# A change to a kernel

A Trainium2 kernel in raw Bass. Each change is traced through the code before it is run; then its result is given, and at the end why.

## The inputs

From the reference program:

~~~python
D_MODEL = 4096
BATCH = 1
SEQ = 256
DEPTH = 1
CHUNK = 64
Q_BLOCK = 128
HEAD_DIM = 128
ATTN_WIDTH = D_MODEL // 2
ATTN_HEADS = ATTN_WIDTH // HEAD_DIM
RNN_WIDTH = D_MODEL // 2
RNN_BLOCKS = 16
RNN_BLOCK_DIM = RNN_WIDTH // RNN_BLOCKS
CONV_W = 4
RG_C = 8.0
N_BRANCH = 2
EPS = 1e-6
IN_SPLITS = (ATTN_WIDTH, ATTN_WIDTH, ATTN_WIDTH, ATTN_WIDTH, ATTN_HEADS, RNN_WIDTH, RNN_WIDTH)
IN_COLS = sum(IN_SPLITS)
kernel_name = "hybrid_fox_rglru_gated_merge"
_drawn_inputs = setup_inputs
def setup_inputs(seed: int = 0) -> dict:
    key = jax.random.key(seed)
    ks = jax.random.split(key, 24)
    D = D_MODEL
    f32 = jnp.float32
    nrm = lambda k, shape, s: jax.random.normal(k, shape, f32) * s
    x = nrm(ks[0], (BATCH, SEQ, D), 1.0)
    c = nrm(ks[1], (BATCH, D), 1.0)
    w_ada = nrm(ks[2], (D, 3 * D), 0.5 * D ** -0.5)
    b_ada = nrm(ks[3], (3 * D,), 0.02)
    norm_w = 1.0 + nrm(ks[4], (D,), 0.02)
    w_in = nrm(ks[5], (D, IN_COLS), D ** -0.5)
    b_f = 3.0 + nrm(ks[6], (ATTN_HEADS,), 0.5)
    q_norm_w = 1.0 + nrm(ks[7], (HEAD_DIM,), 0.02)
    k_norm_w = 1.0 + nrm(ks[8], (HEAD_DIM,), 0.02)
    conv_w = nrm(ks[9], (CONV_W, RNN_WIDTH), CONV_W ** -0.5)
    conv_b = nrm(ks[10], (RNN_WIDTH,), 0.02)
    w_rg_a = nrm(ks[11], (RNN_BLOCKS, RNN_BLOCK_DIM, RNN_BLOCK_DIM), RNN_BLOCK_DIM ** -0.5)
    b_rg_a = nrm(ks[12], (RNN_WIDTH,), 0.02)
    w_rg_x = nrm(ks[13], (RNN_BLOCKS, RNN_BLOCK_DIM, RNN_BLOCK_DIM), RNN_BLOCK_DIM ** -0.5)
    b_rg_x = nrm(ks[14], (RNN_WIDTH,), 0.02)
    a_base = jax.random.uniform(ks[15], (RNN_WIDTH,), f32, 0.9, 0.999)
    sig_l = a_base ** (1.0 / RG_C)
    lru_lambda = jnp.log(sig_l) - jnp.log1p(-sig_l)
    w_br_attn = nrm(ks[16], (ATTN_WIDTH, D), ATTN_WIDTH ** -0.5)
    w_br_rnn = nrm(ks[17], (RNN_WIDTH, D), RNN_WIDTH ** -0.5)
    w_gate = nrm(ks[18], (D, N_BRANCH * D), D ** -0.5)
    b_gate = nrm(ks[19], (N_BRANCH * D,), 0.02)
    w_out = nrm(ks[20], (D, D), D ** -0.5)
    return {"x": x, "c": c, "w_ada": w_ada, "b_ada": b_ada, "norm_w": norm_w,
            "w_in": w_in, "b_f": b_f, "q_norm_w": q_norm_w, "k_norm_w": k_norm_w,
            "conv_w": conv_w, "conv_b": conv_b, "w_rg_a": w_rg_a, "b_rg_a": b_rg_a,
            "w_rg_x": w_rg_x, "b_rg_x": b_rg_x, "lru_lambda": lru_lambda,
            "w_br_attn": w_br_attn, "w_br_rnn": w_br_rnn, "w_gate": w_gate,
            "b_gate": b_gate, "w_out": w_out}
def setup_inputs(seed=0):
    import zlib
    import numpy as np
    out = dict(_drawn_inputs(seed))
    spreads = {}
    factors = {'b_ada': 3.884,
     'norm_w': 8.0,
     'b_f': 6.715,
     'q_norm_w': 8.0,
     'k_norm_w': 8.0,
     'conv_b': 6.569,
     'w_rg_a': 2.871,
     'b_rg_a': 64.0,
     'b_rg_x': 41.322,
     'b_gate': 21.846}
    for name, (base, spread) in spreads.items():
        noise = np.random.default_rng([zlib.crc32(name.encode()), seed]).standard_normal(out[name].shape)
        drawn = base * np.exp(spread * noise) if base else spread * noise
        out[name] = __import__('jax').numpy.asarray(drawn.astype(out[name].dtype))
    for name, factor in factors.items():
        out[name] = (out[name] * factor).astype(out[name].dtype)
    return out
~~~

## The kernel

This version passes the check below. Parts that the changes do not touch are left out, as marked.

~~~python
from contextlib import ExitStack
import concourse.bass as bass
from concourse import mybir
F32 = mybir.dt.float32
F32R = mybir.dt.float32r
ALU = mybir.AluOpType
ACT = mybir.ActivationFunctionType
AX = mybir.AxisListType
P = 128
D = 4096
SEQ = 256
NT = SEQ // P
KT = D // P
HEADS = 16
WIDTH = HEADS * P
BLOCKS = WIDTH // P
TAPS = 4
EPS = 1e-6
CW = 512
UK = 2
BPJ = CW // P
LAND = 4
PARTS = 2
ACCS = 2
CH = D // CW
GU = D // (UK * P)
RU = WIDTH // (UK * P)
XR_COL = 4 * WIDTH + HEADS
K_BLK, V_BLK, ZA_BLK, XR_BLK, ZR_BLK = 16, 32, 48, 64, 80
GROUPS = 8
ADA_T = D // P
KPG = KT // GROUPS
FIRST_SLOTS = 16
FIRST_ACC = 3
FIRST_BY_PE = (9, 17)
WARM = 28
RING = 3
ADA_NUM, ADA_DEN = 4, 5
READY = 9
WIDE = (1, 2, 3, 4, 5, 7)
LOG1P_TERMS = 7
RES_TILES = ADA_T
RES_SLOTS = 4
def ada_slot(i):
    return i * ADA_DEN // ADA_NUM
def ada_done(a):
    return a + 1 - sum(1 for p in FIRST_BY_PE if p <= a) + (a >= ADA_T - 1)
def ada_use(i):
    return max(min(i + 1, 3), ada_slot(i) - 1)
def group_last(g):
    return ada_use(g * ADA_T - 1)
def wave_plan(main=16, aux=8, least=3):
    avail = [0] + [group_last(g) + READY for g in range(1, GROUPS)]
    done, u, out = [0] * (main + aux), 0, []
    while min(done) < GU:
        top = 2 * sum(1 for a in avail if a <= u)
        m = max(((top - done[j], -j) for j in range(main) if done[j] < top), default=None)
        a = max(((top - done[j], -j) for j in range(main, main + aux) if done[j] < top), default=None)
        if m and (m[0] >= min(least, top) or top == GU or not a):
            j = -m[1]
        elif a:
            j = -a[1]
        else:
            u += 1
            continue
        out.append((j, done[j], top))
        u += top - done[j]
        done[j] = top
    return out
PLAN = wave_plan()
ENDING = [j for j, _, k1 in PLAN if k1 == GU]
KINDS = [("za", ZA_BLK, 3 * WIDTH), ("q", 0, 0), ("k", K_BLK, WIDTH), ("v", V_BLK, 2 * WIDTH),
         ("zr", ZR_BLK, XR_COL + WIDTH), ("xr", XR_BLK, XR_COL)]
COLUMNS = {}
# ... lines 75 to 77 left out
JOBS = []
UNITS = []
def add_job(kind, index, units, k0):
    JOBS.append((kind, index, len(UNITS), units, k0))
    for i in range(units):
        UNITS.append((len(JOBS) - 1, k0 + i))
for job, k0, k1 in PLAN:
    add_job("w", (job, k0 == 0, k1 == GU), k1 - k0, k0)
N_A = len(UNITS)
# ... lines 87 to 89 left out
N_R = len(UNITS)
# ... lines 91 to 93 left out
N_O = len(UNITS)
for cc in range(CH):
    add_job("out", cc, GU, 0)
N_ALL = len(UNITS)
N_W_JOBS = len(PLAN)
def last_unit(j):
    return JOBS[j][2] + JOBS[j][3] - 1
FREED = []
by_act = by_dve = 0
for kind, index, *_ in JOBS:
    if kind == "w" and index[1]:
        by_act += 1
        FREED.append(("act", by_act))
    else:
        by_dve += 1
        FREED.append(("dve", by_dve))
FINAL = {}
# ... lines 111 to 113 left out
def is_silu(j):
    kind, index, *_ = JOBS[j]
    return kind == "w" and index[2] and COLUMNS[index[0]][0] in ("za", "zr")
EMPTY_AT, SILU_AT = {}, {}
for j in range(len(JOBS)):
# ... lines 119 to 122 left out
N_F = group_last(GROUPS - 1) + READY + 1
STATS_AT, n_stats, stat_u = {}, 0, 0
for what, blk0 in (("q", 0), ("k", K_BLK)):
    for i in range(4):
        stat_u = max(stat_u, last_unit(FINAL[what, i]) + 3)
        for b in range(BPJ):
            for t in range(NT):
# ... lines 130 to 132 left out
N_RQK = stat_u + 1
N_HEAD = max(N_RQK + 4, last_unit(FINAL["v", 3]) + 3)
HEAD_STEPS = ("turn", "score", "probs", "value", "y")
PE_ORDER = ("score", "value", "y", "probs", "turn")
ACT_ORDER = ("turn", "probs", "score", "y")
DVE_ORDER = ("score", "probs", "value", "y")
HEADS_AT = {}
# ... lines 140 to 142 left out
N_HEADS_END = max(HEADS_AT)
FROW_AT = {}
for h in range(HEADS):
    FROW_AT.setdefault(N_F + 26 if h < 2 else N_HEAD + (h - 1) * 5 // 2 + 4, []).append(h)
assert N_HEADS_END + 2 <= N_A + GU
RG_EVERY = 10
RSUM_AT = [N_R + (q + 1) * 2 * (GU + RU) for q in range(CH // 2)]
RG_START = [N_HEADS_END + 3 + RG_EVERY * n for n in range(BLOCKS)]
assert RG_START[-1] + RG_EVERY + 10 <= N_R + 5
MT_AT = {N_O - RU + 1 + 2 * k: k for k in range(CH)}
RES_AT = {}
# ... lines 154 to 156 left out
class Steps:
    def __init__(self, eng, sem):
        self.eng, self.sem, self.n = eng, sem, 0
        self.last = None
    def did(self, instruction, sem=None, value=None):
        if sem is None:
            self.n += 1
            instruction.then_inc(self.sem, 1)
            self.last = (self.sem, self.n)
        else:
            instruction.then_inc(sem, 1)
            self.last = (sem, value)
    def sync(self):
        if self.last is not None:
            self.eng.wait_ge(*self.last)
def build(nc, x, c, w_ada, b_ada, norm_w, w_in, b_f, q_norm_w, k_norm_w, conv_w, conv_b,
# ... lines 173 to 175 left out
    with ctx:
        top = [(nc.sbuf_base + 31) // 32 * 32]
        def region(nbytes):
            at = top[0]
            top[0] += (nbytes + 31) // 32 * 32
            assert top[0] <= nc.sbuf_usable_end
            return at
        def at(name, shape, dt, offset):
            return nc.alloc_sbuf_tensor_at(name, shape, dt, offset=offset)
        def psum(name, shape):
            return ctx.enter_context(nc.psum_tensor(name, shape, F32))
        def sem(name):
            return ctx.enter_context(nc.semaphore(name))
        K = 1024
# ... lines 190 to 202 left out
        ada_first = at("ada_first", [P, FIRST_SLOTS, 2, CW], F32, blk(32))
# ... lines 204 to 223 left out
        cvec = at("cvec", [P, ADA_T], F32, region(128))
# ... lines 225 to 236 left out
        acc_hi = {g: at(f"acc_hi{g}", [P, 2, CW], F32R, r_hi + (g + 2) * 4 * K if g + 2 < GROUPS else r_scr + 8 * K)
                  for g in WIDE}
        wf = at("wf", [P, KT, HEADS], F32, r_scr)
        wf_parts = at("wf_parts", [P, KT, 3, HEADS], F32R, r_scr + 2 * K)
# ... lines 241 to 278 left out
        landed = [sem(f"landed{i}") for i in range(LAND)]
        ada_first_in = [sem(f"ada_first_in{i}") for i in range(FIRST_SLOTS)]
        ada_in = [sem(f"ada_in{i}") for i in range(RING)]
        hi_rdy, hi_used = sem("hi_rdy"), sem("hi_used")
        split_done, unit_done = sem("split_done"), sem("unit_done")
        acc_free, acc_copied = sem("acc_free"), sem("acc_copied")
        ada_used, ada_by_pe, dve_step = sem("ada_used"), sem("ada_by_pe"), sem("dve_step")
        c_in, small_in, bf_in = sem("c_in"), sem("small_in"), sem("bf_in")
        x_in = [sem(f"x_in{t}") for t in range(NT)]
        silu_c = sem("silu_c")
# ... lines 289 to 291 left out
        xs_rdy, xt_t, xt_rdy = sem("xs_rdy"), sem("xt_t"), sem("xt_rdy")
        colsum, mod_rdy, h_rnd, h_rdy = sem("colsum"), sem("mod_rdy"), sem("h_rnd"), sem("h_rdy")
        sums_hi, sums_lo, modc_rdy = sem("sums_hi"), sem("sums_lo"), sem("modc_rdy")
        first_modc, first_mod = sem("first_modc"), sem("first_mod")
# ... lines 296 to 325 left out
        w_ba_v, w_br_v = rows(w_br_attn), rows(w_br_rnn)
        ada_v = w_ada.rearrange("(p t) (s n) -> p t s n", t=ADA_T, s=3)
        x_v = x.rearrange("b (t p) n -> p (b t) n", p=P)
        y_v = y.rearrange("b (t p) n -> p (b t) n", p=P)
        def weights(n):
            j, k = UNITS[n]
            kind, index = JOBS[j][:2]
            src, col = {"w": (w_in_v, 0), "ga": (w_gate_v, 0), "gr": (w_gate_v, D), "ba": (w_ba_v, 0),
                        "br": (w_br_v, 0), "out": (w_out_v, 0)}[kind]
            col += COLUMNS[index[0]][3] if kind == "w" else index * CW
            return src[:, k * UK:(k + 1) * UK, col:col + CW]
        mt_ps = ps_t[:].rearrange("p a b c d -> p (a b) c d")
        f_dram = nc.dram_tensor("f_dram", (HEADS, SEQ), F32).ap()
        block = ctx.enter_context(nc.Block())
        @block.gpsimd
        def _(pool):
# ... lines 342 to 347 left out
            pool.affine_select(out=mask[:], in_=mask[:], compare_op=ALU.is_ge, fill=-1e30,
                               base=0, pattern=[[-1, P]], channel_multiplier=1).then_inc(consts, 1)
            pool.wait_ge(ada_used, ada_done(GROUPS * ADA_T - 1))
            pool.memset(wf_parts[:, :, 1].bitcast(F32), 0.0).then_inc(f_zero, 1)
            pool.wait_ge(f_cols, 1)
            for h in range(HEADS):
                pool.wait_ge(f_row_in[h % 2], h // 2 * 16 + 16)
                if h:
                    pool.wait_ge(masked, h)
                pool.tensor_scalar(f_diff[:, 0], f_row[:, h % 2, 0:P], f_col[:, 0, h:h + 1], None, ALU.subtract
                                   ).then_inc(fh_rdy, 1)
                pool.tensor_scalar(f_diff[:, 1:3].rearrange("p a s -> p (a s)"), f_row[:, h % 2], f_col[:, 1, h:h + 1],
                                   None, ALU.subtract).then_inc(fh_rdy, 1)
                pool.wait_ge(fh_rdy, h * 3 + 2)
                pool.tensor_tensor(f_diff[:, 0:3:2], f_diff[:, 0:3:2], mask[:].unsqueeze(1).to_broadcast([P, 2, P]),
                                   ALU.subtract).then_inc(fh_rdy, 1)
        @block.sync
        def _(sp_):
            def load(n):
                if n >= LAND:
                    sp_.wait_ge(split_done, n - LAND + 1)
                sp_.dma_start(land[:, n % LAND], weights(n)).then_inc(landed[n % LAND], 16)
            def load_ada(a):
                src = ada_v[:, a % ADA_T, 0:2, a // ADA_T * CW:(a // ADA_T + 1) * CW]
                if a < ADA_T:
                    if a - FIRST_SLOTS in FIRST_BY_PE:
                        sp_.wait_ge(ada_by_pe, FIRST_BY_PE.index(a - FIRST_SLOTS) + 1)
                    elif a >= FIRST_SLOTS:
                        sp_.wait_ge(ada_used, ada_done(a - FIRST_SLOTS))
                    sp_.dma_start(ada_first[:, a % FIRST_SLOTS], src).then_inc(ada_first_in[a % FIRST_SLOTS], 16)
                else:
                    b = a - ADA_T
                    if b >= RING:
                        sp_.wait_ge(ada_used, ada_done(a - RING))
                    sp_.dma_start(ada_ring[:, b % RING], src).then_inc(ada_in[b % RING], 16)
            sp_.dma_start(cvec[:], c.rearrange("b (p t) -> (b p) t", t=ADA_T)).then_inc(c_in, 16)
            for t in range(NT):
                sp_.dma_start(x_full[:, t, :], x_v[:, t, :]).then_inc(x_in[t], 16)
            for a in range(ADA_T):
                load_ada(a)
            ada_at = {}
            for i in range((GROUPS - 1) * ADA_T):
                ada_at.setdefault(ada_slot(i), []).append(ADA_T + i)
            b_gate_v = b_gate.rearrange("(a n) -> a n", a=1)
            b_ada_v = b_ada.rearrange("(a n) -> a n", a=1)
            for n in range(N_ALL):
                load(n)
                for a in ada_at.get(n, []):
                    load_ada(a)
                if n == N_F:
                    sp_.wait_ge(ada_used, ada_done(GROUPS * ADA_T - 1))
                    sp_.dma_start(wf[:], w_in_v[:, :, 4 * WIDTH:XR_COL]).then_inc(wf_in, 16)
                if n == N_F + 22:
                    sp_.wait_ge(f_sum, 1)
                    sp_.dma_start(f_dram, ff[:]).then_inc(f_kept, 16)
                for h in FROW_AT.get(n, []):
                    if h >= 2:
                        sp_.wait_ge(fh_rdy, (h - 1) * 3)
                    else:
                        sp_.wait_ge(f_kept, 16)
                    sp_.dma_start(f_row[:, h % 2], f_dram[h:h + 1, :].to_broadcast([P, SEQ])).then_inc(f_row_in[h % 2], 16)
                for b in range(BLOCKS):
                    if n == RG_START[b] + 6:
                        if b == 0:
                            sp_.wait_ge(scored, HEADS)
                        else:
                            sp_.wait_ge(rg_done, b)
                        sp_.dma_start(wrg[:, 0], w_rg_a[b]).then_inc(wrg_in, 16)
                        sp_.dma_start(wrg[:, 1], w_rg_x[b]).then_inc(wrg_in, 16)
                if N_A <= n < N_O:
                    g, u = divmod(n - N_A, GU + RU)
                    if u == (GU if g == 0 else 6):
                        if g == 0:
                            sp_.wait_ge(scored, HEADS)
                        elif g <= CH:
                            sp_.wait_ge(acc_free, FREED[N_W_JOBS + 2 * g - 1][1])
                        else:
                            sp_.wait_ge(gate_used, g - CH)
                        for t in range(NT):
# ... lines 427 to 460 left out
        @block.scalar
        def _(act):
            def hi(n):
                act.wait_ge(landed[n % LAND], n // LAND * 16 + 16)
                if n >= PARTS:
                    act.wait_ge(hi_used, n - PARTS + 1)
                    act.wait_ge(split_done, n - PARTS + 1)
                act.activation(w_hi[:, n % PARTS], land[:, n % LAND], ACT.Copy).then_inc(hi_rdy, 1)
            def scale_x(i):
                for t in range(NT):
                    part = x_full[:, t, i * 1024:(i + 1) * 1024]
                    act.activation(part, part, ACT.Copy, scale=rstd[:, t:t + 1]).then_inc(xs_rdy, 1)
            def take_xt(i):
                act.wait_ge(xt_t, i + 1)
                act.activation(xt[:, 2 * i:2 * i + 2], turned_bank(i), ACT.Copy).then_inc(xt_rdy, 1)
            def round_sums(g):
                if g == GROUPS - 1:
                    act.wait_ge(ada_used, ada_done(GROUPS * ADA_T - 1))
                else:
                    act.wait_ge(ada_used, ada_done((g + 1) * ADA_T - 1))
                act.activation(acc_hi[g][:], acc[:, g], ACT.Copy).then_inc(sums_hi, 1)
            def mod_tiles(g, kks):
                act.wait_ge(modc_rdy, g)
                if g == 1:
                    act.wait_ge(xt_rdy, KT // 2)
                for kk in kks:
                    part = xt[:, g * KPG + kk].rearrange("p t d -> p (t d)")
                    act.activation(part, part, ACT.Identity, bias=modc[:, 0, kk:kk + 1], scale=modc[:, 1, kk:kk + 1]
                                   ).then_inc(mod_rdy, 1)
            def round_h(g):
                act.wait_ge(mod_rdy, g * KPG)
                part = slice(g * KPG, (g + 1) * KPG)
                act.activation(h_hi[:, part], xt[:, part], ACT.Copy).then_inc(h_rnd, 1)
            def round_first(k):
                act.activation(h_hi[:, k].rearrange("p t d -> p (t d)"), xt[:, k].rearrange("p t d -> p (t d)"),
                               ACT.Identity, bias=modc[:, 0, k:k + 1], scale=modc[:, 1, k:k + 1]).then_inc(h_rnd, 1)
            def mod_first(k):
                part = xt[:, k].rearrange("p t d -> p (t d)")
                act.activation(part, part, ACT.Identity, bias=modc[:, 0, k:k + 1], scale=modc[:, 1, k:k + 1]
                               ).then_inc(first_mod, 1)
            one = lambda v: v.rearrange("(a b) -> a b", b=P)
            act.dma_start(raw1[0:64, :], one(b_ada)[0:64, :]).then_inc(small_in, 16)
            act.dma_start(raw1[64:96, :], one(norm_w)).then_inc(small_in, 16)
            act.dma_start(raw1[96:97, :], one(q_norm_w)).then_inc(small_in, 16)
            act.dma_start(raw1[97:98, :], one(k_norm_w)).then_inc(small_in, 16)
            act.wait_ge(c_in, 16)
            act.activation(csig[:], cvec[:], ACT.Sigmoid).then_inc(c_sig, 1)
            act.dma_start(raw2[0:64, :], conv_w.rearrange("t (a b) -> (t a) b", b=P)).then_inc(small_in, 16)
            act.dma_start(raw2[64:80, :], one(conv_b)).then_inc(small_in, 16)
            act.dma_start(raw2[80:96, :], one(b_rg_a)).then_inc(small_in, 16)
            act.dma_start(raw2[96:112, :], one(b_rg_x)).then_inc(small_in, 16)
            act.dma_start(raw2[112:128, :], one(lru_lambda)).then_inc(small_in, 16)
            act.dma_start(bf_col[:], b_f.rearrange("(a b) -> a b", b=1)).then_inc(bf_in, 16)
            act.wait_ge(consts, 3)
            act.activation(ones_r[:], ones[:], ACT.Copy).then_inc(ones_rdy, 1)
            for t in range(NT):
                act.wait_ge(x_in[t], 16)
                if t:
                    act.wait_ge(ss_rdy, t)
                act.activation(x_sq[:], x_full[:, t], ACT.Square, accum_out=mx[:, t:t + 1]).then_inc(ss_rdy, 1)
            act.wait_ge(ms_rdy, 1)
            act.activation(mx[:], mx[:], ACT.Sqrt).then_inc(rt_rdy, 1)
            act.wait_ge(rstd_rdy, 1)
# ... lines 524 to 585 left out
                    act.wait_ge(m2_rdy, n + 1)
                    act.activation(bx[:], bx[:], ACT.Sqrt, scale=2.0).then_inc(mult_rdy, 1)
                if off == RG_EVERY + 7:
                    act.wait_ge(hh_rdy, n + 1)
                    act.activation(yr_hi[:, n].rearrange("p t d -> p (t d)"), hh[:], ACT.Copy).then_inc(yr_h, 1)
            def mt_round(k):
                act.wait_ge(mt_t, k + 1)
                act.activation(h_hi[:, k * BPJ:(k + 1) * BPJ], mt_ps, ACT.Copy).then_inc(mt_h, 1)
            n_stat = n_silu = 0
            for n in range(PARTS, N_ALL):
                hi(n)
                j = UNITS[n - PARTS][0]
                if n - PARTS == last_unit(j) and FREED[j][0] == "act":
                    act.wait_ge(unit_done, n - PARTS + 1)
                    b0 = COLUMNS[JOBS[j][1][0]][2]
                    act.activation(store[:, b0:b0 + BPJ].rearrange("p b t d -> p t b d"),
                                   ps_acc[:, j % ACCS].rearrange("p t (b d) -> p t b d", d=P), ACT.Copy
                                   ).then_inc(acc_copied, 1)
                for g in range(1, GROUPS):
                    if n == group_last(g) + 1 and g in WIDE:
                        round_sums(g)
                    if n == group_last(g) + 4:
                        mod_tiles(g, range(KPG // 2))
                    if n == group_last(g) + 5:
                        mod_tiles(g, range(KPG // 2, KPG))
                    if n == group_last(g) + 6:
                        round_h(g)
                if n == N_F + 2:
                    act.wait_ge(wf_in, 16)
                    act.activation(wf_parts[:, :, 0], wf[:], ACT.Copy).then_inc(wf_hi, 1)
                if n == N_F + 7:
                    act.wait_ge(f_done, 1)
                    act.activation(f_more[:], bank4[2 * HEADS:3 * HEADS, 0:SEQ], ACT.Copy).then_inc(f_shift, 1)
                if n == N_F + 8:
                    act.wait_ge(lf_in, 1)
                    act.activation(lt[:, 1], lt[:, 0], ACT.Exp, scale=-1.0).then_inc(lf_e, 1)
                    act.wait_ge(sp_in, 1)
                    act.activation(spt[:, 1], spt[:, 0], ACT.Exp, scale=-1.0).then_inc(sp_e, 1)
                for jq, b, t in STATS_AT.get(n, []):
                    act.wait_ge(acc_free, FREED[jq][1])
                    if n_stat:
                        act.wait_ge(stat, n_stat)
                    else:
                        act.wait_ge(f_sum, 1)
                    act.activation(junk[:], store[:, b, t], ACT.Square, accum_out=rqk[:, b, t:t + 1]
                                   ).then_inc(stat, 1)
# ... lines 632 to 653 left out
                        act.activation(gate[:], gate[:], ACT.Sigmoid).then_inc(gate_rdy, 1)
                if n + 2 in RSUM_AT:
                    q = RSUM_AT.index(n + 2)
                    act.wait_ge(res_used, (q + 1) * RES_TILES)
                    if q:
                        act.wait_ge(rsum, q)
                    act.activation(racc_hi[:], racc[:], ACT.Copy).then_inc(racc_h, 1)
                if n - 2 in MT_AT:
                    mt_round(MT_AT[n - 2])
        @block.vector
        def _(dve):
            st = Steps(dve, dve_step)
            def lo(n):
                dve.wait_ge(hi_rdy, n + 1)
                if n >= PARTS:
                    dve.wait_ge(unit_done, n - PARTS + 1)
                dve.tensor_tensor(w_lo[:, n % PARTS], land[:, n % LAND], w_hi[:, n % PARTS].bitcast(F32),
                                  ALU.subtract).then_inc(split_done, 1)
            def ada(a):
                g, t = divmod(a, ADA_T)
                flat = acc[:, g or FIRST_ACC].rearrange("p s n -> p (s n)")
                if g == 0:
                    dve.wait_ge(ada_first_in[t % FIRST_SLOTS], t // FIRST_SLOTS * 16 + 16)
                    src = ada_first[:, t % FIRST_SLOTS].rearrange("p s n -> p (s n)")
                else:
                    b = a - ADA_T
                    dve.wait_ge(ada_in[b % RING], b // RING * 16 + 16)
                    src = ada_ring[:, b % RING].rearrange("p s n -> p (s n)")
                if a == ADA_T - 1:
                    dve.wait_ge(ada_used, ada_done(a) - 2)
                    for part in (slice(0, CW // 2), slice(CW // 2, CW)):
                        sums = acc[:, FIRST_ACC, :, part]
                        dve.scalar_tensor_tensor(sums, ada_first[:, t % FIRST_SLOTS, :, part], cvec[:, t:t + 1], sums,
                                                 ALU.mult, ALU.add).then_inc(ada_used, 1)
                    return
                if t == 0:
                    ins = dve.tensor_scalar(flat, src, cvec[:, 0:1], None, ALU.mult)
                else:
                    dve.wait_ge(ada_used, ada_done(a) - 1)
                    ins = dve.scalar_tensor_tensor(flat, src, cvec[:, t:t + 1], flat, ALU.mult, ALU.add)
                ins.then_inc(ada_used, 1)
            def mod_columns(k0, k1, bank, sums, *signal):
                if k0 < KPG:
                    found = bank[:].rearrange("p (s k n) -> p s k n", s=2, k=2)[:, :, :, 0]
                else:
                    found = bank[:, 0:2 * KPG].rearrange("p (s k) -> p s k", s=2)
                dve.wait_ge(colsum, sums)
                part = slice(k0 % KPG, k0 % KPG + k1 - k0)
                bias = cols[:, 0:2 * KT].rearrange("p (s k) -> p s k", s=2)
                if k0 // KPG in WIDE:
                    turned_sums = acc[:, k0 // KPG]
                    for i, rows in enumerate((ps_c, ps_d)):
                        st.did(dve.transpose(turned_sums[:, i], rows[:]))
                    st.sync()
                    for q in range(P // 32):
                        own = slice(q * 32, q * 32 + 32)
                        found = turned_sums[own].rearrange("p s (k b) -> p s k b", k=KPG)[:, :, :, q * 32]
                        st.did(dve.tensor_tensor(modc[own, :, part], found, bias[own, :, k0:k1], ALU.add))
                else:
                    st.did(dve.tensor_tensor(modc[:, :, part], found, bias[:, :, k0:k1], ALU.add))
                st.sync()
                st.did(dve.scalar_tensor_tensor(modc[:, 1, part], modc[:, 1, part], 1.0,
                                                cols[:, 2 * KT + k0:2 * KT + k1], ALU.add, ALU.mult), *signal)
            def mod_tile(k):
                part = xt[:, k].rearrange("p t d -> p (t d)")
                kk = k % KPG
                return dve.tensor_scalar(part, part, modc[:, 1, kk:kk + 1], modc[:, 0, kk:kk + 1], ALU.mult, ALU.add)
            def mod_group(g):
                if g > 1:
                    dve.wait_ge(mod_rdy, (g - 1) * KPG)
                else:
                    dve.wait_ge(h_rdy, 3)
                mod_columns(g * KPG, (g + 1) * KPG, ps_c, g + 2, modc_rdy, g)
            def low_sums(g):
                dve.wait_ge(sums_hi, WIDE.index(g) + 1)
                dve.tensor_tensor(acc_lo[:, g], acc[:, g], acc_hi[g][:].bitcast(F32), ALU.subtract).then_inc(sums_lo, 1)
            def low_part(k0, k1):
                dve.tensor_tensor(h_lo[:, k0:k1], xt[:, k0:k1], h_hi[:, k0:k1].bitcast(F32), ALU.subtract
                                  ).then_inc(h_rdy, 1)
            def low_tiles(g):
                dve.wait_ge(h_rnd, g + 4)
                dve.wait_ge(mod_rdy, g * KPG)
                low_part(g * KPG, (g + 1) * KPG)
            def log1p_ratio(t):
                st.did(dve.tensor_scalar(t(2), t(1), 2.0, None, ALU.add))
                st.sync()
                st.did(dve.reciprocal(t(2), t(2)))
            def log1p_square(t):
                st.sync()
                st.did(dve.tensor_tensor(t(3), t(1), t(2), ALU.mult))
                st.sync()
                st.did(dve.tensor_tensor(t(4), t(3), t(3), ALU.mult))
                st.sync()
                st.did(dve.tensor_scalar(t(2), t(4), 1.0 / (2 * LOG1P_TERMS + 1), None, ALU.mult))
            def log1p_terms(t, top, low):
                for k in range(top, low - 1, -1):
                    st.sync()
                    st.did(dve.scalar_tensor_tensor(t(2), t(2), 1.0 / (2 * k + 1), t(4), ALU.add, ALU.mult))
            def log1p_end(t):
                st.sync()
                st.did(dve.scalar_tensor_tensor(t(2), t(2), 1.0, t(3), ALU.add, ALU.mult))
            dve.wait_ge(c_in, 16)
            dve.wait_ge(c_sig, 1)
            st.did(dve.tensor_tensor(cvec[:], cvec[:], csig[:], ALU.mult), silu_c, 1)
            st.sync()
            def params():
                dve.wait_ge(cols_t, 1)
                st.did(dve.tensor_copy(cols[:, 0:98], bank4[:, 0:98]))
                dve.wait_ge(cols_t, 2)
                st.did(dve.tensor_copy(prm[:], bank5[:, 0:P]))
                st.sync()
                st.did(dve.scalar_tensor_tensor(cols[:, 98:99], cols[:, 96:97], float(P) ** -0.5,
                                                cols[:, 97:98], ALU.mult, ALU.mult), cols_rdy, 1)
                st.did(dve.scalar_tensor_tensor(spt[:, 0], prm[:, 112:128], -1.0, prm[:, 112:128], ALU.mult,
                                                ALU.max), sp_in, 1)
            def softplus(off):
                part = lambda k: spt[:, k]
# ... lines 771 to 778 left out
                if off == 3:
                    log1p_end(part)
                    st.did(dve.tensor_scalar(spt[:, 5], prm[:, 112:128], -1.0, 0.0, ALU.mult, ALU.max))
                    st.sync()
                    st.did(dve.scalar_tensor_tensor(spt[:, 5], spt[:, 2], 2.0, spt[:, 5], ALU.mult, ALU.add))
                    st.sync()
                    st.did(dve.tensor_scalar(sp[:, 0], spt[:, 5], 8.0, None, ALU.mult))
                    st.did(dve.tensor_scalar(sp[:, 1], spt[:, 5], -8.0, None, ALU.mult))
            for a in range(ADA_T):
                if a not in FIRST_BY_PE:
                    ada(a)
# ... lines 790 to 797 left out
            dve.wait_ge(xt_rdy, KT // 2)
            mod_columns(0, KPG // 2, ps_c, 1, first_modc, 1)
            mod_columns(KPG // 2, KPG, ps_d, 2, first_modc, 2)
            lo(0)
            for k in range(KPG // 2):
                dve.wait_ge(h_rnd, k + 1)
                st.did(mod_tile(k))
                st.sync()
                low_part(k, k + 1)
            lo(1)
            dve.wait_ge(h_rnd, KPG)
            dve.wait_ge(first_mod, KPG // 2)
            low_part(KPG // 2, KPG)
            def empty(j):
                kind, index, *_ = JOBS[j]
# ... lines 813 to 847 left out
            def silu_mul(j):
                b0 = COLUMNS[JOBS[j][1][0]][2]
                part = store[:, b0:b0 + BPJ]
                dve.tensor_tensor(part, ps_acc[:, j % ACCS].rearrange("p t (b d) -> p b t d", d=P), part,
                                  ALU.mult).then_inc(acc_free, 1)
            def f_step(off):
                part = lambda k: lt[:, k]
                if off == 7:
# ... lines 856 to 859 left out
                    st.sync()
                    st.did(dve.scalar_tensor_tensor(lt[:, 0], lt[:, 5], -1.0, lt[:, 5], ALU.mult, ALU.max), lf_in, 1)
                if off == 10:
                    dve.wait_ge(lf_e, 1)
# ... lines 864 to 872 left out
                if off == 15:
                    log1p_end(part)
                    st.did(dve.tensor_scalar(lt[:, 5], lt[:, 5], 0.0, None, ALU.min))
                    st.sync()
                    st.did(dve.scalar_tensor_tensor(lt[:, 5], lt[:, 2], -2.0, lt[:, 5], ALU.mult, ALU.add))
# ... lines 878 to 884 left out
            def head_pre(h):
                if h:
                    dve.wait_ge(turned, h)
                qk = store[:, 0:2 * HEADS].rearrange("p (s b) t d -> p s b t d", s=2)
                r = rqk[:].rearrange("p (s b) t -> p s b t", s=2)
                for s in range(2):
                    dve.tensor_tensor(qn[:, s], qk[:, s, h], r[:, s, h].unsqueeze(2).to_broadcast([P, NT, P]),
                                      ALU.mult).then_inc(qn_rdy, 1)
            def head_step(step, h):
                if step == "score":
# ... lines 895 to 898 left out
                    if h:
                        dve.wait_ge(pr_rdy, h * 2)
                    dve.tensor_reduce(mx[:, 0:1], ps_s[:, 0], AX.X, ALU.max, negate=True).then_inc(mx_rdy, 1)
                    dve.tensor_reduce(mx[:, 1:2], ps_s[:, 1:3], AX.XY, ALU.max, negate=True).then_inc(mx_rdy, 1)
                if step == "probs":
                    dve.wait_ge(pr_rdy, 2 * h + 2)
# ... lines 905 to 917 left out
            def rg_step(off, n):
                if off == 7:
                    dve.wait_ge(tap0, n + 1)
                    for back in range(1, TAPS):
                        tap = n + 16 * (TAPS - 1 - back)
                        st.did(dve.scalar_tensor_tensor(
                            xc[:, back:], rt[n % 2][:, 0:2].rearrange("p a b -> p (a b)")[:, :SEQ - back],
                            prm[:, tap:tap + 1], xc[:, back:], ALU.mult, ALU.add),
                            *((xc_rdy, n + 1) if back == TAPS - 1 else ()))
                        st.sync()
                if off == RG_EVERY + 2:
# ... lines 929 to 932 left out
                if off == RG_EVERY + 3:
                    st.sync()
                    dve.scalar_tensor_tensor(bx[:], th[:], 1.3e-35, bx[:], ALU.max, ALU.mult
                                             ).then_inc(m2_rdy, 1)
                if off == RG_EVERY + 5:
# ... lines 938 to 953 left out
            def res_sum(q, t):
                i = q * RES_TILES + t
                dve.wait_ge(res_in[i % RES_SLOTS], i // RES_SLOTS * 16 + 16)
                src = res_land[:, i % RES_SLOTS]
                if t == 0:
                    if q:
                        dve.wait_ge(rsum, q)
                    else:
                        dve.wait_ge(yr_rdy, BLOCKS)
                    ins = dve.tensor_scalar(racc[:], src, cvec[:, 0:1], None, ALU.mult)
                else:
                    dve.wait_ge(res_used, i)
                    ins = dve.scalar_tensor_tensor(racc[:], src, cvec[:, t:t + 1], racc[:], ALU.mult, ALU.add)
                ins.then_inc(res_used, 1)
            def mt_lo(k):
                dve.wait_ge(mt_h, k + 1)
                dve.tensor_tensor(h_lo[:, k * BPJ:(k + 1) * BPJ], mt_ps,
                                  h_hi[:, k * BPJ:(k + 1) * BPJ].bitcast(F32), ALU.subtract).then_inc(mt_rdy, 1)
            ada_at = {}
            for i in range((GROUPS - 1) * ADA_T):
                ada_at.setdefault(ada_use(i), []).append(ADA_T + i)
            n_silu = 0
            for n in range(N_ALL):
                soon = [j for j in EMPTY_AT.get(n, []) if j + 1 < len(JOBS) and JOBS[j + 1][3] <= 2]
                for j in soon:
                    empty(j)
                if n >= PARTS:
                    lo(n)
                for j in EMPTY_AT.get(n, []):
                    if j not in soon:
                        empty(j)
                if n in SILU_AT:
                    n_silu += 1
                    dve.wait_ge(z_sig, n_silu)
                    silu_mul(SILU_AT[n])
                for g in range(1, GROUPS):
                    if n == group_last(g) + 1 and g in WIDE:
                        low_sums(g)
                    if n == group_last(g) + 3:
                        mod_group(g)
                    if n == group_last(g) + 7:
                        low_tiles(g)
                for a in ada_at.get(n, []):
                    ada(a)
                if n == N_F + 3:
                    dve.wait_ge(wf_hi, 1)
                    dve.tensor_tensor(wf_parts[:, :, 2], wf[:], wf_parts[:, :, 0].bitcast(F32),
                                      ALU.subtract).then_inc(wf_rdy, 1)
                f_step(n - N_F)
                softplus(n - N_F - 22)
                if n == N_RQK:
                    dve.wait_ge(stat, 2 * HEADS * NT)
                    dve.tensor_scalar(rqk[:], rqk[:], 1.0 / P, EPS, ALU.mult, ALU.add).then_inc(stat_ms, 1)
                if n == N_RQK + 2:
                    dve.wait_ge(stat_sq, 1)
                    st.did(dve.reciprocal(rqk[:], rqk[:]))
                    st.sync()
                for step in DVE_ORDER:
                    if step in HEADS_AT.get(n - 2, {}):
                        head_step(step, HEADS_AT[n - 2][step])
# ... lines 1014 to 1042 left out
        def _(pe):
            def left(n):
                j, k = UNITS[n]
                parts = {"ba": (ya_hi, ya_lo), "br": (yr_hi, yr_lo)}.get(JOBS[j][0], (h_hi, h_lo))
                return [lambda kk, t, part=part: part[:, k * UK + kk, t] for part in parts]
            def unit(n):
                j, k = UNITS[n]
# ... lines 1050 to 1056 left out
                if n == N_ALL - 1:
                    last_unit_by_rows(par, l_hi, l_lo, n)
                    return
                if n < UK:
                    for kk in range(UK):
# ... lines 1062 to 1069 left out
                    for kk in range(UK):
                        pe.wait_ge(h_rdy, 3 if n else kk + 1)
                        for t in range(NT):
                            ins = pe.matmul(ps_acc[:, par, t], l_lo(kk, t), w_hi[:, n % PARTS, kk], start=False,
# ... lines 1074 to 1076 left out
                    pe.matmul(ps_acc[:, par, t], l_hi(kk, t), w_lo[:, n % PARTS, kk], start=False, stop=last
                              ).then_inc(unit_done, 1)
                    return
                for kk in range(UK):
                    for t in range(NT):
# ... lines 1082 to 1087 left out
            def low_weights(n, par, l_hi, last):
                pe.wait_ge(split_done, n + 1)
                for kk in range(UK):
                    for t in range(NT):
                        ins = pe.matmul(ps_acc[:, par, t], l_hi(kk, t), w_lo[:, n % PARTS, kk],
                                        start=False, stop=last and kk == UK - 1)
                ins.then_inc(unit_done, 1)
            def last_unit_by_rows(par, l_hi, l_lo, n):
                for t in range(NT):
                    for kk in range(UK):
                        pe.matmul(ps_acc[:, par, t], l_hi(kk, t), w_hi[:, n % PARTS, kk], start=False, stop=False)
                        pe.matmul(ps_acc[:, par, t], l_lo(kk, t), w_hi[:, n % PARTS, kk], start=False, stop=False)
                    if t == 0:
                        pe.wait_ge(split_done, n + 1)
                    for kk in range(UK):
                        ins = pe.matmul(ps_acc[:, par, t], l_hi(kk, t), w_lo[:, n % PARTS, kk],
                                        start=False, stop=kk == UK - 1)
                    ins.then_inc(unit_done, 1)
            def first_tile(a, kks):
                pe.wait_ge(ada_first_in[a % FIRST_SLOTS], a // FIRST_SLOTS * 16 + 16)
                for kk in kks:
                    for s in range(2):
                        ins = pe.matmul(first_columns(s, kk)[:, 0:1],
                                        ada_first[:, a % FIRST_SLOTS, s, kk * P:(kk + 1) * P], cvec[:, a:a + 1],
                                        start=a == FIRST_BY_PE[0] and s == 0 and kk % (KPG // 2) == 0, stop=False,
                                        skip_group_check=True)
                return ins
            def first_sums(kks):
                pe.wait_ge(ones_rdy, 1)
                for kk in kks:
                    for s in range(2):
                        ins = pe.matmul(first_columns(s, kk), acc[:, FIRST_ACC, s, kk * P:(kk + 1) * P],
                                        ones_r[:].bitcast(F32),
                                        start=False, stop=True, skip_group_check=True)
                ins.then_inc(colsum, 1)
            def sum_ada(g):
                if g > 1:
# ... lines 1125 to 1127 left out
                if g in WIDE:
                    pe.wait_ge(sums_lo, WIDE.index(g) + 1)
                    for s, rows in enumerate((ps_c, ps_d)):
                        pe.matmul(rows[:], ones_r[:], acc_hi[g][:, s], start=True, stop=False)
                        ins = pe.matmul(rows[:], ones_r[:], acc_lo[:, g, s], start=False, stop=True)
                    ins.then_inc(colsum, 1)
                    return
                pe.wait_ge(ada_used, ada_done((g + 1) * ADA_T - 1))
                for s in range(2):
                    for kk in range(KPG):
                        ins = pe.matmul(ps_c[:, s * KPG + kk:s * KPG + kk + 1], acc[:, g, s, kk * P:(kk + 1) * P],
                                        ones_r[:, 0:1].bitcast(F32), start=True, stop=True)
                ins.then_inc(colsum, 1)
            def f_product():
                pe.wait_ge(wf_rdy, 1)
                pe.wait_ge(f_zero, 1)
                for k in range(KT):
                    h_parts = [a[:, k].rearrange("p t n -> p (t n)") for a in (h_hi, h_lo)]
                    pe.matmul(bank4[0:3 * HEADS, 0:SEQ], wf_parts[:, k].rearrange("p c h -> p (c h)"), h_parts[0],
                              start=k == 0, stop=False, skip_group_check=True)
                    ins = pe.matmul(bank4[0:HEADS, 0:SEQ], wf_parts[:, k, 0], h_parts[1], start=False,
                                    stop=k == KT - 1, skip_group_check=True)
                ins.then_inc(f_done, 1)
# ... lines 1151 to 1213 left out
            def mt_turn(k):
                if k:
                    pe.wait_ge(mt_rdy, k)
                pe.wait_ge(gate_used, k + 1)
                for kk in range(BPJ):
                    for t in range(NT):
                        ins = pe.transpose(mt_ps[:, kk, t], merged[:, k, t, kk * P:(kk + 1) * P], ident[:])
                ins.then_inc(mt_t, 1)
            def turn_x(i):
                pe.wait_ge(xs_rdy, (i // 4 + 1) * NT)
                if i >= 4:
                    pe.wait_ge(xt_rdy, i - 3)
                for kk in range(2):
                    for t in range(NT):
                        k = 2 * i + kk
                        ins = pe.transpose(turned_bank(i)[:, kk, t], x_full[:, t, k * P:(k + 1) * P], ident[:])
                ins.then_inc(xt_t, 1)
# ... lines 1231 to 1235 left out
            for i in range(KT // 2):
                turn_x(i)
                if i in (3, 9):
                    first_tile(FIRST_BY_PE[i // 6], range(KPG)).then_inc(ada_by_pe, 1)
            pe.wait_ge(cols_rdy, 1)
            pe.wait_ge(ada_first_in[(ADA_T - 4) % FIRST_SLOTS], (ADA_T - 4) // FIRST_SLOTS * 16 + 16)
            for _ in range(WARM):
                pe.transpose(bank5[:, 0:P], ident[:], ident[:])
            for half in range(2):
                pe.wait_ge(ada_used, ada_done(ADA_T - 2) + 1 + half)
                first_sums(range(half * KPG // 2, (half + 1) * KPG // 2))
            for _ in range(WARM // 4):
# ... lines 1248 to 1288 left out
_INS = ["x", "c", "w_ada", "b_ada", "norm_w", "w_in", "b_f", "q_norm_w", "k_norm_w", "conv_w", "conv_b",
        "w_rg_a", "b_rg_a", "w_rg_x", "b_rg_x", "lru_lambda", "w_br_attn", "w_br_rnn", "w_gate", "b_gate",
        "w_out"]
def kernel(**inputs):
# ... lines 1293 to 1297 left out
    for name in _INS:
        a = np.ascontiguousarray(inputs[name])
        arrays[f"in_{name}"] = a
        args.append(nc.dram_tensor(f"in_{name}", a.shape, mybir.dt.from_np(a.dtype), kind="ExternalInput").ap())
    out = nc.dram_tensor("out_y", (1, SEQ, D), F32, kind="ExternalOutput").ap()
# ... lines 1303 to 1306 left out
~~~

## The check

Each version is built for the chip and then run in the instruction-level simulator with its race detector on. The run must end, and the outputs must be finite and agree with the reference within bounds. A version can fail by a data race, a semaphore race, a deadlock, NaN or inf, wrong values, a read of memory that it has not written, or a refusal by the build. The simulator fills memory that was never written with NaN and refuses most reads of bytes that still belong to an earlier tile. The race detector takes semaphore waits and drains, with what follows from them, as order. Queue order serves between TensorE's matmuls and transposes, except in the row-tile case below; on another engine it does not order a compute instruction's write after an earlier compute instruction's read, whatever the distance. It also counts as data races, when nothing orders them, two engines on one PSUM bank and 32-partition quadrant, reads included; two matmuls from different row tiles of one tiling mode into one bank and quadrant; and two Pool instructions in which different Q7 cores both read or both write the same 16 partitions, the cores being counted from each operand's start partition. A wait on an engine's compute instruction covers its earlier compute instructions. Most reads of SBUF or PSUM bytes last written under another tensor's name are refused, padding included.

## Change 1, to the kernel above

~~~diff
--- before.py
+++ after.py
@@ -35,18 +35,22 @@
 FIRST_BY_PE = (9, 17)
 WARM = 28
 RING = 3
+EARLY = 4
+LAST_REST = 4
 ADA_NUM, ADA_DEN = 4, 5
 READY = 9
-WIDE = (1, 2, 3, 4, 5, 7)
+WIDE = range(1, GROUPS)
 LOG1P_TERMS = 7
 RES_TILES = ADA_T
 RES_SLOTS = 4
+def ada_pace(i):
+    return i * ADA_DEN // ADA_NUM + (LAST_REST if i >= (GROUPS - 2) * ADA_T else 0)
 def ada_slot(i):
-    return i * ADA_DEN // ADA_NUM
+    return min(i, 3) if i < EARLY + RING - 1 else ada_pace(i)
 def ada_done(a):
     return a + 1 - sum(1 for p in FIRST_BY_PE if p <= a) + (a >= ADA_T - 1)
 def ada_use(i):
-    return max(min(i + 1, 3), ada_slot(i) - 1)
+    return max(min(i + 1, 8), ada_pace(i) - 1)
 def group_last(g):
     return ada_use(g * ADA_T - 1)
 def wave_plan(main=16, aux=8, least=3):
@@ -369,18 +373,19 @@
                 sp_.dma_start(land[:, n % LAND], weights(n)).then_inc(landed[n % LAND], 16)
             def load_ada(a):
                 src = ada_v[:, a % ADA_T, 0:2, a // ADA_T * CW:(a // ADA_T + 1) * CW]
-                if a < ADA_T:
+                if a < ADA_T + EARLY:
                     if a - FIRST_SLOTS in FIRST_BY_PE:
                         sp_.wait_ge(ada_by_pe, FIRST_BY_PE.index(a - FIRST_SLOTS) + 1)
                     elif a >= FIRST_SLOTS:
                         sp_.wait_ge(ada_used, ada_done(a - FIRST_SLOTS))
                     sp_.dma_start(ada_first[:, a % FIRST_SLOTS], src).then_inc(ada_first_in[a % FIRST_SLOTS], 16)
                 else:
-                    b = a - ADA_T
+                    b = a - ADA_T - EARLY
                     if b >= RING:
                         sp_.wait_ge(ada_used, ada_done(a - RING))
+                    if a == (GROUPS - 1) * ADA_T:
+                        sp_.wait_ge(colsum, GROUPS)
                     sp_.dma_start(ada_ring[:, b % RING], src).then_inc(ada_in[b % RING], 16)
-            sp_.dma_start(cvec[:], c.rearrange("b (p t) -> (b p) t", t=ADA_T)).then_inc(c_in, 16)
             for t in range(NT):
                 sp_.dma_start(x_full[:, t, :], x_v[:, t, :]).then_inc(x_in[t], 16)
             for a in range(ADA_T):
@@ -479,11 +484,11 @@
                 else:
                     act.wait_ge(ada_used, ada_done((g + 1) * ADA_T - 1))
                 act.activation(acc_hi[g][:], acc[:, g], ACT.Copy).then_inc(sums_hi, 1)
-            def mod_tiles(g, kks):
+            def mod_tiles(g):
                 act.wait_ge(modc_rdy, g)
                 if g == 1:
                     act.wait_ge(xt_rdy, KT // 2)
-                for kk in kks:
+                for kk in range(KPG):
                     part = xt[:, g * KPG + kk].rearrange("p t d -> p (t d)")
                     act.activation(part, part, ACT.Identity, bias=modc[:, 0, kk:kk + 1], scale=modc[:, 1, kk:kk + 1]
                                    ).then_inc(mod_rdy, 1)
@@ -499,6 +504,7 @@
                 act.activation(part, part, ACT.Identity, bias=modc[:, 0, k:k + 1], scale=modc[:, 1, k:k + 1]
                                ).then_inc(first_mod, 1)
             one = lambda v: v.rearrange("(a b) -> a b", b=P)
+            act.dma_start(cvec[:], c.rearrange("b (p t) -> (b p) t", t=ADA_T)).then_inc(c_in, 16)
             act.dma_start(raw1[0:64, :], one(b_ada)[0:64, :]).then_inc(small_in, 16)
             act.dma_start(raw1[64:96, :], one(norm_w)).then_inc(small_in, 16)
             act.dma_start(raw1[96:97, :], one(q_norm_w)).then_inc(small_in, 16)
@@ -604,10 +610,8 @@
                 for g in range(1, GROUPS):
                     if n == group_last(g) + 1 and g in WIDE:
                         round_sums(g)
-                    if n == group_last(g) + 4:
-                        mod_tiles(g, range(KPG // 2))
                     if n == group_last(g) + 5:
-                        mod_tiles(g, range(KPG // 2, KPG))
+                        mod_tiles(g)
                     if n == group_last(g) + 6:
                         round_h(g)
                 if n == N_F + 2:
@@ -672,11 +676,11 @@
             def ada(a):
                 g, t = divmod(a, ADA_T)
                 flat = acc[:, g or FIRST_ACC].rearrange("p s n -> p (s n)")
-                if g == 0:
-                    dve.wait_ge(ada_first_in[t % FIRST_SLOTS], t // FIRST_SLOTS * 16 + 16)
-                    src = ada_first[:, t % FIRST_SLOTS].rearrange("p s n -> p (s n)")
+                if a < ADA_T + EARLY:
+                    dve.wait_ge(ada_first_in[a % FIRST_SLOTS], a // FIRST_SLOTS * 16 + 16)
+                    src = ada_first[:, a % FIRST_SLOTS].rearrange("p s n -> p (s n)")
                 else:
-                    b = a - ADA_T
+                    b = a - ADA_T - EARLY
                     dve.wait_ge(ada_in[b % RING], b // RING * 16 + 16)
                     src = ada_ring[:, b % RING].rearrange("p s n -> p (s n)")
                 if a == ADA_T - 1:
@@ -989,7 +993,7 @@
                 for g in range(1, GROUPS):
                     if n == group_last(g) + 1 and g in WIDE:
                         low_sums(g)
-                    if n == group_last(g) + 3:
+                    if n == group_last(g) + 4:
                         mod_group(g)
                     if n == group_last(g) + 7:
                         low_tiles(g)
~~~

### Trace

1. The diff, in order.
 - Constants: `EARLY = 4`, `LAST_REST = 4`. `WIDE` becomes `range(1, GROUPS)` and gains group 6, touching `acc_hi[6]`, `acc_lo[:, 6]`, `ps_d`, `sums_hi` and `sums_lo`. `ada_pace`, `ada_slot` and `ada_use` alter load and use times, hence `N_F`.
 - `load_ada`: tiles 32..35 go to `ada_first` slots 0..3, the ring index shifts by 4, and tile 224 gets a wait on `colsum`.
 - The `cvec` load moves from the sync queue to the scalar queue (`c_in`).
 - `mod_tiles` handles four tiles at once, at `group_last(g) + 5`.
 - `ada` on DVE reads tiles 32..35 from `ada_first`.
 - `mod_group` moves from +3 to +4.

2. Plan. `group_last(1..7)` = 37, 77, 117, 157, 197, 237, 281; only the last moved (it was 277). Ready times are 46, 86, 126, 166, 206, 246, 290. Running `wave_plan` by hand, main jobs 0..15 take units 0..31, then aux jobs follow. At top 14, job 22 ends at u=284 and job 23 at u=292. Both 286 (old) and 290 (new) fall between those two, so `PLAN` is the same list as before. `N_A`, `FREED` and `ENDING` (2..10, 0, 1, 11..15, then aux) do not change. `N_F` goes from 287 to 291.

3. Does the later `N_F` strand a waiter? The first q statistics come from job 6, whose last unit is 311, so they sit at 314 at the earliest. ACT waits there for `f_sum`. The sync engine already waits for `f_sum` at `N_F + 22` = 313 with only units up to 313 loaded, so the producer has to run within that window in any case; part of it is left out. The offsets within the f chain are unchanged. Main jobs end at unit 341, so `N_HEAD` is at least 344, after the row loads at 317. `N_HEADS_END` does not depend on `N_F` in the printed lines.

4. Early tiles. a=32 waits `ada_used >= ada_done(16)` = 16, which covers the read of tile 16 in slot 0. a=33 has a-16 = 17, in `FIRST_BY_PE`, so it waits `ada_by_pe >= 2`, the PE read of tile 17 in slot 1. a=34 and 35 wait 17 and 18. DVE waits `ada_first_in[a % 16]` for 32//16*16+16 = 48, the third DMA on that semaphore. The earlier waits for 32 on slots 0 and 1 are met before the third DMA is issued, so no increments mix.

5. Can a copy into `store` hit slots 0..3 while tiles 32..35 live there? `ada_first` starts at `blk(32)`. A slot is 4 KiB and a block 1 KiB, so slots 0..3 are blocks 32..47, the v columns. The `COLUMNS` assignment is left out. `ENDING` puts jobs 12..15 at places 12..15, which `KINDS` gives to v if it follows that order. Those jobs have units 24..31 in the first wave. DVE reads tiles 32..35 at n = 1, 2, 3, 4. ACT's copy waits `unit_done` 26, which follows `split_done` from DVE's later `lo`, so the reads are ordered before it. Job 0, at place 10, would be a k job in blocks below 32.

6. Ring. b = a-36. Tile 36 (i=4) loads at n=3, tile 37 at 3, tile 38 at 7. Tile 39 at 8 is the first with b=3 and waits for tile 36, which DVE uses at `ada_use(4)` = 5. Slot i=8 is 10 and waits for a use at 6. In the middle, i=100 loads at 125, used at 124; the load needs `split_done` 122, i.e. `lo(121)`, already done. The slots 0,1,2,3,3,3,7,8 are monotone, so loads stay in order. Last: i=223 loads at 282, is used at 281 and needs `lo(278)`. Reader and loader both use `b % RING` with the same b. Nothing blocks.

7. Group 6 as wide. `acc_hi[6]` has g+2 = 8, not below `GROUPS`, so it lands at `r_scr + 8K`, the same bytes as `acc_hi[7]`. Can `round_sums(7)` overwrite `acc_hi6` while PE or DVE still reads it? `first_sums` gives `colsum` 2 and group g brings it to g+2, so group 6 makes 8 = `GROUPS`. `if a == (GROUPS - 1) * ADA_T: sp_.wait_ge(colsum, GROUPS)` holds tile 224. DVE's `ada(224)` waits for that DMA, and ACT's `round_sums(7)` waits for all of `ada_used`. This chain orders PE's reads before the write. DVE's `low_sums(6)` precedes its later `ada` increments, so it is covered too. `acc_hi7` is then written whole before it is read, so each name reads its own bytes.

8. Does that wait on the sync engine close a cycle? Tile 224 is i=192, at slot 240+4 = 244, after `load(244)`. `sum_ada(6)` needs `sums_lo` from DVE at 238 and `sums_hi` from ACT at 238, all within the weights already loaded. The old schedule had DVE wait for this sum at 240, so the PE call point lies within reach of `lo(240)`. DVE wants tile 224 at 243, after `mod_group(6)` at 241. No cycle.

9. Other memory of group 6. `wf` and `wf_parts` occupy `r_scr` up to 8K (2K + 6K), and `acc_hi6` begins at 8K. Other tenants of that range are left out. `acc_lo[:, 6]` lies inside a tensor already indexed to 7; its placement is left out. `WIDE.index` works on a range: groups 1..7 give waits 1..7, matching the increment counts. `ps_d` takes the row sum as for groups 5 and 7; the first lines of `sum_ada` are left out. DVE transposes into `acc[:, 6]` after `colsum` 8, which follows `sums_lo` and through it ACT's read.

10. Move of `mod_group` and `mod_tiles`. DVE at +4 does `lo` first, then waits `colsum`. ACT at +5 waits `modc_rdy` g, rounds at +6, and DVE takes the low part at +7, where its `lo` needs ACT's `hi` at +7, after the rounding. First use is at +9 at the earliest. The rewrite of `modc` still waits `mod_rdy (g - 1) * KPG`. Four increments per group remain, so the thresholds hold.

11. `cvec`. HWDGE may be issued from ACT. DVE and ACT both wait `c_in` 16 before reading, and ACT issues the DMA before its own wait. `silu_c` still follows.

12. Weighing. No printed line yields a fault. The riskiest new access is ACT's write of `acc_hi7` over `acc_hi6`, closed by the `colsum` wait before tile 224. The v-block reuse comes next, closed by the late v copies. Remaining doubt lies in unseen tenants of `r_scr + 8K`. The forecast is a pass.

Verdict before the run: it passes the check (chance of passing: 83 in 100).

### Result

The version passed the check. It also gave the right result on a Trainium2 chip.

## Why change 1 passed

A near version failed with a data race:

~~~text
RaceCondition: Single-core race (core 0)
WRITE(ada_first_57) without proper synchronization with prior op READ(ada_first_57) which is PE instruction #51, but this WRITE is only synchronized with PE instructions through #26. The current op is SDMA packets on HWDGE queue of SP (qSPDynamicHW) engines 0,1,2,3,4,5,6,7,8,9,10,11,12,13,14,15 (#37 on engine 0).
Prior Instruction I-12751 :  PE Matmult wait:S[ada_first_in1]>=32 out=[dt.float32@ps_c_set:[[512, 128], [1, 1]]] in=[dt.float32@cvec_77_set+17:[[32, 128], [1, 1]], dt.float32@ada_first_57_set+1024:[[16384, 128], [1, 128]]] start_tensor_calc=False stop_tensor_calc=False tile_size=(128, 128) tile_position=(0, 0) 
[cut]
~~~

From that version to this one:

~~~diff
--- before.py
+++ after.py
@@ -374,5 +374,5 @@
             def load_ada(a):
                 src = ada_v[:, a % ADA_T, 0:2, a // ADA_T * CW:(a // ADA_T + 1) * CW]
-                if a < ADA_T:
+                if a < ADA_T + EARLY:
                     if a - FIRST_SLOTS in FIRST_BY_PE:
                         sp_.wait_ge(ada_by_pe, FIRST_BY_PE.index(a - FIRST_SLOTS) + 1)
@@ -382,8 +382,4 @@
                 else:
                     b = a - ADA_T - EARLY
-                    if b < 0:
-                        sp_.wait_ge(ada_used, ada_done(a - FIRST_SLOTS))
-                        sp_.dma_start(ada_first[:, a % FIRST_SLOTS], src).then_inc(ada_first_in[a % FIRST_SLOTS], 16)
-                        return
                     if b >= RING:
                         sp_.wait_ge(ada_used, ada_done(a - RING))
~~~

The version holds because every reused buffer keeps its release. The easiest place to break was tile 33: it reuses `ada_first` slot 1, whose last reader is PE, since 33 - 16 = 17 is in `FIRST_BY_PE`. With `if a < ADA_T + EARLY:` it reaches `sp_.wait_ge(ada_by_pe, FIRST_BY_PE.index(a - FIRST_SLOTS) + 1)`, a wait for 2.

The near version sent tiles 32 to 35 through `if b < 0:`. Tile 33 then waited only for `ada_used` at `ada_done(17)` = 16. DVE skips tile 17, so that count says nothing about PE. The message names exactly this pair: a PE read of `ada_first_57_set+1024` (slot 1) with `cvec_77_set+17`, against a DMA write from the SP queue. The rule that such a write must be ordered after the read comes from the message and the check; that a DMA's semaphore wait happens on the issuing sequencer comes from the Trainium skill's page on DMA.

The second shared place is `acc_hi[6]` and `acc_hi[7]`, both at `r_scr + 8 * K`. `sp_.wait_ge(colsum, GROUPS)` before tile 224 puts PE's reads for group 6 ahead of the chain that ends in ACT's `round_sums(7)`. A version without that wait was not run.

The trace in hindsight. The forecast was right. Step 4 decided it: it found the wait for `ada_by_pe` 2 on tile 33, the line whose absence the near version's message shows. Step 7 closed another risk, with the count of 8 on `colsum` correct.

Step 5 is false in "Job 0, at place 10": counted from 0, as for jobs 12..15, `ENDING` has 2..10 at places 0 to 8, so job 0 is at place 9 and job 1 at place 10. The conclusion about the v blocks does not depend on it.

Steps 3, 5, 8 and 9 rested partly on left-out lines: the f chain, the `COLUMNS` assignment, where PE calls `sum_ada(6)`, and the tenants above `r_scr + 8 * K`. The pass settles these for this version.

To carry over. When later tiles are sent into a ring that two engines read, check for each reused slot which engine read it last and that the load waits for that read, by that engine's own semaphore or by what follows from it; a count kept by the other reader does not cover it unless that reader has waited for the read first.
